# A change to a kernel

A Trainium2 kernel in raw Bass. Each change is traced through the code before it is run; then its result is given, and at the end why.

## The inputs

From the reference program:

~~~python
D_MODEL = 1024
BATCH = 1
SEQ = 256
DEPTH = 4
CHUNK = 64
Q_BLOCK = 128
N_MIXERS = 3
RMS_EPS = 1e-6
NEG_INF = -1e30
SB_HEADS = 16
SB_HEAD_DIM = 64
MLA_HEADS = 16
MLA_NOPE = 64
MLA_ROPE = 32
MLA_V = 64
MLA_Q_RANK = 384
MLA_KV_RANK = 256
ROPE_THETA = 10000.0
SWA_Q_HEADS = 16
SWA_KV_HEADS = 4
SWA_HEAD_DIM = 64
SWA_WINDOW = 128
SWA_WINDOW_CHUNKS = SWA_WINDOW // CHUNK
SWA_KEYS = SWA_WINDOW_CHUNKS * CHUNK
REL_BUCKETS = 32
REL_MAX_DIST = 128
FFN_HIDDEN = -(-8 * D_MODEL // (3 * 256)) * 256
N_SB = (DEPTH + 2) // 3
N_MLA = (DEPTH + 1) // 3
N_SWA = DEPTH // 3
kernel_name = 'interleaved_stickbreak_mla_swa_sink_trunk'
_drawn_inputs = setup_inputs
def setup_inputs(seed: int = 0) -> dict:
    key = jax.random.key(seed)
    ks = iter(jax.random.split(key, 32))
    def w(shape, fan_in):
        return jax.random.normal(next(ks), shape, jnp.float32) * fan_in ** -0.5
    def gain(shape):
        return 1.0 + 0.02 * jax.random.normal(next(ks), shape, jnp.float32)
    def small(shape, s=0.02):
        return s * jax.random.normal(next(ks), shape, jnp.float32)
    D = D_MODEL
    swa_qkv_w = (SWA_Q_HEADS + 2 * SWA_KV_HEADS) * SWA_HEAD_DIM
    return {
        'x': jax.random.normal(next(ks), (BATCH, SEQ, D), jnp.float32),
        'attn_norm': gain((DEPTH, D)),
        'ffn_norm': gain((DEPTH, D)),
        'final_norm': gain((D,)),
        'rel_bias': small((REL_BUCKETS, SWA_Q_HEADS), 0.5),
        'sb_w_qkv': w((N_SB, D, 3 * SB_HEADS * SB_HEAD_DIM), D),
        'sb_w_o': w((N_SB, SB_HEADS * SB_HEAD_DIM, D), SB_HEADS * SB_HEAD_DIM),
        'mla_w_down': w((N_MLA, D, MLA_Q_RANK + MLA_KV_RANK + MLA_ROPE), D),
        'mla_q_norm': gain((N_MLA, MLA_Q_RANK)),
        'mla_kv_norm': gain((N_MLA, MLA_KV_RANK)),
        'mla_w_uq': w((N_MLA, MLA_Q_RANK, MLA_HEADS * (MLA_NOPE + MLA_ROPE)), MLA_Q_RANK),
        'mla_w_ukv': w((N_MLA, MLA_KV_RANK, MLA_HEADS * (MLA_NOPE + MLA_V)), MLA_KV_RANK),
        'mla_w_o': w((N_MLA, MLA_HEADS * MLA_V, D), MLA_HEADS * MLA_V),
        'swa_w_qkv': w((N_SWA, D, swa_qkv_w), D),
        'swa_b_qkv': small((N_SWA, swa_qkv_w)),
        'swa_sinks': small((N_SWA, SWA_Q_HEADS), 0.5),
        'swa_w_o': w((N_SWA, SWA_Q_HEADS * SWA_HEAD_DIM, D), SWA_Q_HEADS * SWA_HEAD_DIM),
        'swa_b_o': small((N_SWA, D)),
        'ffn_w_gate': w((DEPTH, D, FFN_HIDDEN), D),
        'ffn_w_up': w((DEPTH, D, FFN_HIDDEN), D),
        'ffn_w_down': w((DEPTH, FFN_HIDDEN, D), FFN_HIDDEN),
    }
def setup_inputs(seed=0):
    import zlib
    import numpy as np
    out = dict(_drawn_inputs(seed))
    spreads = {}
    factors = {'final_norm': 9.047,
     'mla_q_norm': 8.0,
     'mla_kv_norm': 8.0,
     'swa_b_qkv': 21.956,
     'swa_sinks': 64.0,
     'swa_b_o': 22.312,
     'rel_bias': 6.766}
    for name, (base, spread) in spreads.items():
        noise = np.random.default_rng([zlib.crc32(name.encode()), seed]).standard_normal(out[name].shape)
        drawn = base * np.exp(spread * noise) if base else spread * noise
        out[name] = __import__('jax').numpy.asarray(drawn.astype(out[name].dtype))
    for name, factor in factors.items():
        out[name] = (out[name] * factor).astype(out[name].dtype)
    return out
~~~

## The kernel

This version passes the check below. Parts that the changes do not touch are left out, as marked.

~~~python
import math
from collections import namedtuple
from contextlib import ExitStack
import numpy as np
import concourse.bass as bass
from concourse import mybir
FP32 = mybir.dt.float32
FP32R = mybir.dt.float32r
BF16 = mybir.dt.bfloat16
ALU = mybir.AluOpType
ACT = mybir.ActivationFunctionType
AX_X = mybir.AxisListType.X
P = 128
D = 1024
SEQ = 256
DEPTH = 4
CHUNK = 64
HEADS = 16
HD = 64
KT = D // P
PAIRS = KT // 2
PAIRS_OF_HEADS = HEADS // 2
FFN = -(-8 * D // (3 * 256)) * 256
FFN_CHUNKS = FFN // 256
FFN_T = FFN // P
# ... lines 26 to 29 left out
SB_SCALE = HD ** -0.5
MLA_SCALE = (HD + ROPE) ** -0.5
SWA_SCALE = HD ** -0.5
# ... lines 33 to 41 left out
GATE_BANKS, UP_BANKS, DOWN_BANKS, OUT_LAST_BANK = (0, 2), (4, 6), (2, 3), 3
# ... lines 43 to 54 left out
PIECES = [(u, c * UNIT // n, (c + 1) * UNIT // n) for u, n in enumerate((4, 4, 2)) for c in range(n)]
SHARED = 8 * HEADS * SEQ + 8 * D + 20 * SEQ
# ... lines 57 to 74 left out
def trunk(nc, w, x_in, consts, gains, bv, rel_rows, rel_scratch, out):
    ctx = ExitStack()
    with ctx:
# ... lines 78 to 82 left out
        w_hi = [sb(f"w_hi{i}", [P, UNIT], FP32R) for i in range(SPLIT_SLOTS)]
        w_lo = [sb(f"w_lo{i}", [P, UNIT], FP32R) for i in range(SPLIT_SLOTS)]
        x = sb("x", [P, KT, SEQ])
        x_split = sb("x_split", [P, KT, 2, SEQ], FP32R)
        x_hi, x_lo = x_split[:, :, 0, :], x_split[:, :, 1, :]
        shared = -(-nc.sbuf_base // 32) * 32
        sb("shared", [P, SHARED // 4])
        def placed(name, shape, dt, at):
            return nc.alloc_sbuf_tensor_at(name, shape, dt, offset=shared + at)
# ... lines 92 to 99 stand in the diff
        soft_at = -(-nc.sbuf_base // 32) * 32
        sb("soft", [P, 2, 768])
        soft_split = nc.alloc_sbuf_tensor_at("soft_split", [P, 2, 768], FP32R, offset=soft_at)
        turned = nc.alloc_sbuf_tensor_at("turned", [P, 2, 768], FP32, offset=soft_at)
        neg_sums = sb("neg_sums", [P, 2 * P], FP32R)
        neg_tri, neg_one = neg_sums[:, 0:P], neg_sums[:, P:2 * P]
        scratch = sb("scratch", [P, 6 * 512])
        table = sb("table", [P, C_TABLE])
        vec = sb("vec", [P, G_WIDTH])
# ... lines 109 to 112 left out
        ident_b = sb("ident_b", [P, P], BF16)
# ... lines 114 to 116 left out
        ss = sb("ss", [P, 2, SEQ])
# ... lines 118 to 126 left out
        bank = [two_banks[i // 2][:, 512 * (i % 2):512 * (i % 2) + 512] for i in range(8)]
# ... lines 128 to 132 left out
        lat_hi, lat_lo = o_hi, o_lo
# ... lines 134 to 151 left out
        def both(t):
            return t.unsqueeze(1).to_broadcast([P, 2, SEQ])
        def out_pair(j):
            return x[:, 2 * j:2 * j + 2, :]
        late_squares = (ss[:, 1, :], rope_k[:, :])
        last_squares = scratch[:, 5 * 512:5 * 512 + SEQ]
        def own(h):
            return slice(HD * h, HD * h + HD)
        def others(h):
            return own(1 - h)
        def head_blocks(v):
            return v.rearrange("p (h b q) -> p h b q", h=2, b=2)
        def window_q(r):
            return q_all[:, 2 * r:2 * r + 2, :].rearrange("p a s -> p (a s)").rearrange(
# ... lines 166 to 168 left out
        def window_weights(g):
            return q_all[:, 8 + 2 * (g % 4):10 + 2 * (g % 4), :].rearrange("p a s -> p (a s)")
# ... lines 171 to 191 left out
        cast_done = sem("cast_done")
        lut_summed = sem("lut_summed")
        lut_copied = sem("lut_copied")
        lut_stored = sem("lut_stored")
        rel_loaded = sem("rel_loaded")
        squared = sem("squared")
        two_squared = sem("two_squared")
        scaled = sem("scaled")
        out_ready = sem("out_ready")
        out_stored = sem("out_stored")
        def signals(tag, names):
            return namedtuple(f"Signals_{tag}", names)(*(sem(f"{n}_{tag}") for n in names.split()))
# ... lines 204 to 215 stand in the diff
            return w_hi[slot][:, t * n:(t + 1) * n], w_lo[slot][:, t * n:(t + 1) * n]
        block = ctx.enter_context(nc.Block())
        @block.sync
        def _(sp):
            def piece(i):
                u, first, last = PIECES[i]
                sp.dma_start(raw[u][:, first:last], w[u, :, first:last]).then_inc(piece_loaded[i], 16)
            sp.dma_start(x[:, 0:4, :], x_in[:, 0:4, :]).then_inc(x_loaded[0], 16)
# ... lines 224 to 240 left out
        def _(pool):
# ... lines 242 to 246 left out
            def masks():
                pool.wait_ge(one_loaded, 16)
                pool.tensor_copy(ident_b[:, :], ident).then_inc(cast_done, 1)
                pool.wait_ge(masks_loaded, 16)
                pool.tensor_copy(mask_b[:, :], scratch[:, 0:MASKS]).then_inc(cast_done, 1)
            def model_squares(n):
                tiles = KT if n < NORMS - 1 else KT - 1
                for k in range(tiles):
                    if n % 2 and k >= 6:
                        pool.wait_ge(two_squared, n // 2 * 2 + k - 5)
                        dst = sq_sum if k == 6 else ss[:, 0, :]
# ... lines 258 to 260 left out
                        else:
                            ins.then_inc(norm.ss, 1)
# ... lines 263 to 265 left out
                    elif n < NORMS - 1:
                        pool.wait_ge(norm.lo, 8 * n + (KT if n % 2 and k >= 4 else k + 1))
                    else:
                        pool.wait_ge(norm.x_new, 8 * (n - 1) + k + 1)
                    dst = sq_sum if k == 0 else sq
                    step(pool.tensor_tensor(dst[:, :], x[:, k, :], x[:, k, :], ALU.mult))
                    if k == tiles - 1:
                        pool.tensor_tensor(ss[:, 0, :], sq_sum[:, :], sq[:, :], ALU.add).then_inc(norm.ss, 1)
                    elif k:
                        step(pool.tensor_tensor(sq_sum[:, :], sq_sum[:, :], sq[:, :], ALU.add))
                    if n == NORMS - 1:
                        pool.tensor_scalar(x[:, k, :], x[:, k, :], gain(n, k), 1.0, ALU.mult,
                                           ALU.mult).then_inc(scaled, 1)
            def ffn_products(i):
                f, past = ffn, FFN_CHUNKS * i
                for c in range(FFN_CHUNKS):
                    gate, value = ffn_buf(c, 1), ffn_buf(c, 2)
                    pool.wait_ge(f.silu, past + c + 1)
                    pool.tensor_tensor(gate, gate, both(rstd[:, 0:SEQ]), ALU.mult).then_inc(f.scaled, 1)
                    pool.wait_ge(f.scaled, past + c + 1)
                    pool.wait_ge(f.u_new, past + c + 1)
                    pool.tensor_tensor(value, gate, value, ALU.mult).then_inc(f.hid, 1)
            def latent_squares():
                c = latent
                m = mixer[1]
                pool.wait_ge(norm.rstd, 2 + 1)
                pool.tensor_tensor(rope_k[:, :], rstd[:, 0:SEQ], table[:, C_KROPE:C_KROPE + SEQ],
                                   ALU.mult).then_inc(m.rope_tab, 1)
                for count, (half, tiles) in enumerate(((1, range(KV_TILE, KV_TILE + KVR_T)),
                                                       (0, range(Q_TILE, Q_TILE + QR_T)))):
                    for k in tiles:
                        pool.wait_ge(c.c_new, k // 2 + 1)
                        dst = sq_sum if k == tiles[0] else sq
                        step(pool.tensor_tensor(dst[:, 0:SEQ], lat[:, k, :], lat[:, k, :], ALU.mult))
                        if k == tiles[-1]:
                            pool.tensor_tensor(ss[:, half, :], sq_sum[:, 0:SEQ], sq[:, 0:SEQ],
                                               ALU.add).then_inc(c.ss, 1)
                            pool.wait_ge(c.ss, count + 1)
                        elif k > tiles[0]:
                            step(pool.tensor_tensor(sq_sum[:, 0:SEQ], sq_sum[:, 0:SEQ], sq[:, 0:SEQ], ALU.add))
            def mla_products():
                m = mixer[1]
                for p in range(PAIRS_OF_HEADS):
                    pool.wait_ge(m.inv_new, p + 1)
                    pr, s = mla_weights(p), small[:, p % 4, :]
                    for a in range(2):
# ... lines 312 to 328 stand in the diff
                    pool.wait_ge(m.r_new, g + 1)
                    pr = buf(g % 4, 512).rearrange("p (c s) -> p c s", c=4)
                    r = small[:, g % 4, 12:16].unsqueeze(2).to_broadcast([P, 4, P])
                    pool.tensor_tensor(pr, pr, r, ALU.mult).then_inc(m.p_new, 1)
            def relative_bias():
                pool.wait_ge(lut_copied, 1)
                rows = rel_lut[:, :].unsqueeze(1).to_broadcast([16, CHUNK, 192])
                pool.dma_start(rel_scratch, rows).then_inc(lut_stored, 16)
                pool.wait_ge(lut_stored, 16)
                for a in range(2):
                    src = bass.AP(rel_scratch.tensor, a * CHUNK * 192 + CHUNK - 1,
                                  [[191, CHUNK], [2 * CHUNK * 192, GROUPS], [1, P]])
                    pool.dma_start(rel_bias[HD * a:HD * a + HD, :, :], src).then_inc(rel_loaded, 16)
            for i in range(DEPTH):
# ... lines 343 to 350 stand in the diff
                    latent_squares()
                    mla_products()
                elif i == 2:
                    swa_products()
                model_squares(2 * i + 1)
                ffn_products(i)
            model_squares(NORMS - 1)
        @block.scalar
        def _(act):
# ... lines 360 to 364 left out
            def split(u):
# ... lines 366 to 370 left out
                act.activation(w_hi[slot][:, :], raw[slot][:, :], ACT.Copy).then_inc(hi_done, 1)
            def split_piece(i):
                u, first, last = PIECES[i]
                act.wait_ge(piece_loaded[i], 16)
                act.activation(w_hi[u][:, first:last], raw[u][:, first:last],
                               ACT.Copy).then_inc(hi_done if last == UNIT else piece_hi, 1)
            def norm_hi(n, k):
                if n:
                    act.wait_ge(norm.x_new, 8 * (n - 1) + k + 1)
                act.activation(x_hi[:, k, :], x[:, k, :], ACT.Identity, scale=gain(n, k)).then_inc(norm.hi, 1)
            def first_guess(s, count, first, last):
                act.wait_ge(s.ms, count)
                t = step(act.activation(guess[:, first:last], ms[:, first:last], ACT.Ln))
                act.wait_ge(act_step, t)
                act.activation(guess[:, first:last], guess[:, first:last], ACT.Exp, scale=-0.5).then_inc(s.guess, 1)
# ... lines 386 to 395 left out
            def value_half(m, b_used, n, half):
                act.wait_ge(unit_used, b_used)
                act.wait_ge(norm.rstd, n + 1)
                for t in range(2):
                    act.activation(v_all[:, t, 512 * half:512 * half + 512], bank[SB_V_BANKS[half][t]][:, :],
                                   ACT.Identity, scale=rstd[:, SEQ + t:SEQ + t + 1]).then_inc(m.v_new, 1)
            def stick_breaking(i):
                m, b, n = mixer[i], MIXER_BASE[i], 2 * i
                split(b + 3)
                first_guess(norm, n + 1, 0, SEQ + TOKEN_SUMS[n])
                split(b + 4)
                value_half(m, b + 2, n, 0)
                split(b + 5)
                value_half(m, b + 4, n, 1)
# ... lines 410 to 418 stand in the diff
                    act.wait_ge(one_loaded, 16)
# ... lines 420 to 426 stand in the diff
                    act.wait_ge(act_step, t)
                    act.activation(e, e, ACT.Ln, bias=1.0).then_inc(m.ln, 1)
                def weights(p):
                    act.wait_ge(m.sums, p + 1)
                    act.activation(buf(2, 768), two_banks[p % 2][:, 0:768], ACT.Exp).then_inc(m.att, 1)
                def out_hi(p):
                    act.wait_ge(m.av, p + 1)
                    act.activation(o_hi[:, p, :], bank[6 + p % 2][:, 0:SEQ], ACT.Copy).then_inc(m.o_hi, 1)
                for p in range(KT):
# ... lines 436 to 438 left out
                    if p < KT - 1:
                        split(b + 8 + p)
                        qk_hi(p + 1)
# ... lines 442 to 444 left out
            def latent_attention(i):
                m, b, n, c = mixer[i], MIXER_BASE[i], 2 * i, latent
# ... lines 447 to 451 left out
                first_guess(norm, n + 1, 0, SEQ + TOKEN_SUMS[n])
# ... lines 453 to 459 left out
                act.activation(k_all[HD:P, 0, :], bank[0][HD:P, 0:SEQ], ACT.Copy).then_inc(m.krope_new, 1)
                act.wait_ge(m.krope_new, 1)
                act.dma_start(k_all[HD:P, 1:HEADS, :],
                              k_all[HD:P, 0:1, :].to_broadcast([HD, HEADS - 1, SEQ])).then_inc(m.kfill, 16)
                split(b + 5)
                def value_part(t, half):
# ... lines 466 to 469 left out
                    act.activation(v_all[:, t, 512 * half:512 * half + 512], bank[MLA_V_BANKS[2 * t + half]][:, :],
                                   ACT.Identity, scale=rstd_c[:, 512 + t:513 + t]).then_inc(m.v_new, 1)
# ... lines 472 to 479 left out
                def exps(p):
# ... lines 481 to 484 left out
                    for late, keys in enumerate((slice(0, P), slice(P, 384))):
                        for a in range(2):
                            act.activation(pr[:, a, keys], lg[:, a, keys], ACT.Exp,
                                           bias=s[:, 4 + 2 * late + a:5 + 2 * late + a],
                                           scale=MLA_SCALE).then_inc(m.exp_new, 1)
                def copy_pt(p):
                    act.wait_ge(m.pt, p + 1)
                    if p >= 2:
                        act.wait_ge(m.av, p - 1)
                    act.activation(mla_turned(p), two_banks[3][:, :].rearrange("p (a s) -> p a s", a=2)[:, :, 0:384],
                                   ACT.Copy).then_inc(m.pt_new, 1)
                def out_hi(p):
                    act.wait_ge(m.av, p + 1)
                    act.activation(o_hi[:, p, :], mla_out(p)[:, 0:SEQ], ACT.Copy).then_inc(m.o_hi, 1)
# ... lines 499 to 512 left out
            def window_attention(i):
                m, b, n = mixer[i], MIXER_BASE[i], 2 * i
                def biased(t):
                    for a in range(2):
                        act.wait_ge(m.q_tmp, t + 1)
                        tile = (8 + a) if t == 0 else 2 * (t - 1) + a
                        dst = k_all[:, a, :].rearrange("p (c s) -> p c s", c=4) if t == 0 else window_q(t - 1)[:, :, a, :]
                        src = buf(4 + t % 2, 512)[:, a * SEQ:(a + 1) * SEQ].rearrange("p (c s) -> p c s", c=4)
                        act.activation(dst, src, ACT.Identity,
# ... lines 522 to 532 left out
                def copy_pt(g):
                    act.wait_ge(m.pt, g + 1)
                    if g >= 4:
                        act.wait_ge(m.av, g - 3)
                    pt, to = bank[6 + g % 2], window_weights(g)
                    act.activation(to[0:HD, 0:P], pt[0:HD, 0:P], ACT.Copy).then_inc(m.pt_new, 1)
                    act.activation(to[:, P:512], pt[:, P:512], ACT.Copy).then_inc(m.pt_new, 1)
                def out_hi(r):
                    act.wait_ge(m.av, 2 * r + 2)
                    act.activation(o_hi[:, 2 * r:2 * r + 2, :], pair(r), ACT.Copy).then_inc(m.o_hi, 1)
                split(b + 3)
                first_guess(norm, n + 1, 0, SEQ + TOKEN_SUMS[n])
# ... lines 545 to 575 left out
            def swiglu(i):
                f, b, n, past = ffn, FFN_BASE[i], 2 * i + 1, FFN_CHUNKS * i
                def gate_half(c):
# ... lines 579 to 581 left out
                    act.activation(ffn_buf(c, 0), halves(GATE_BANKS[c % 2], 1), ACT.Copy).then_inc(f.g_part, 1)
                def up_half(c):
# ... lines 584 to 586 left out
                    act.activation(ffn_buf(c, 2), halves(UP_BANKS[c % 2], 1), ACT.Copy).then_inc(f.u_part, 1)
# ... lines 588 to 592 left out
                def hid_hi_part(c):
                    act.wait_ge(f.hid, past + c + 1)
                    act.activation(hid_split[:, 2 * c:2 * c + 2, 0, :], ffn_buf(c, 2), ACT.Copy).then_inc(f.hi, 1)
                for c in range(FFN_CHUNKS):
                    gate_half(c)
                    if c == 0:
# ... lines 599 to 601 left out
                        first_guess(norm, n + 1, 0, SEQ + TOKEN_SUMS[n])
# ... lines 603 to 614 left out
                for _, is_split, e in DOWN_EVENTS:
                    if is_split:
                        split(b + DOWN_UNIT + e + SPLIT_SLOTS)
                    elif i < DEPTH - 1:
                        norm_hi(n + 1, e)
                    elif e == KT - 1:
                        act.wait_ge(norm.x_new, 8 * n + KT)
# ... lines 622 to 643 left out
            first_guess(norm, NORMS, 0, SEQ)
        @block.vector
        def _(dve):
# ... lines 647 to 651 left out
            def split(u):
# ... lines 653 to 656 left out
                dve.tensor_tensor(w_lo[slot][:, :], raw[slot][:, :], w_hi[slot][:, :].bitcast(FP32),
                                  ALU.subtract).then_inc(lo_done, 1)
            def split_quarter(u, q):
# ... lines 660 to 662 left out
                ins = dve.tensor_tensor(w_lo[slot][:, cols], raw[slot][:, cols], w_hi[slot][:, cols].bitcast(FP32),
                                        ALU.subtract)
                if q == 3:
                    ins.then_inc(lo_done, 1)
            def split_piece(i):
                u, first, last = PIECES[i]
# ... lines 669 to 672 left out
                dve.tensor_tensor(w_lo[u][:, first:last], raw[u][:, first:last],
                                  w_hi[u][:, first:last].bitcast(FP32),
                                  ALU.subtract).then_inc(lo_done if last == UNIT else piece_lo, 1)
            def norm_lo(n, k):
                dve.wait_ge(norm.hi, 8 * n + k + 1)
                dve.scalar_tensor_tensor(x_lo[:, k, :], x[:, k, :], gain(n, k), x_hi[:, k, :].bitcast(FP32),
                                         ALU.mult, ALU.subtract).then_inc(norm.lo, 1)
            def refine(s, count, first, last, dst):
                dve.wait_ge(s.guess, count)
                g, v, r = guess[:, first:last], ms[:, first:last], dst[:, first:last]
                step(dve.tensor_tensor(r, g, g, ALU.mult))
                step(dve.scalar_tensor_tensor(r, r, -0.5, v, ALU.mult, ALU.mult))
                dve.scalar_tensor_tensor(r, r, 1.5, g, ALU.add, ALU.mult).then_inc(s.rstd, 1)
                dve.wait_ge(s.rstd, count)
            def mean_square(n):
                width = SEQ + TOKEN_SUMS[n]
                dve.wait_ge(norm.sums, n + 1)
                dve.tensor_scalar(ms[:, 0:width], bank[6][:, 0:width], 1.0 / D, EPS, ALU.mult,
                                  ALU.add).then_inc(norm.ms, 1)
            def model_rstd(n):
                mean_square(n)
                refine(norm, n + 1, 0, SEQ + TOKEN_SUMS[n], rstd)
            R = rstd[:, 0:SEQ]
            def out_projection(i):
                u, n = FFN_BASE[i] - 4, 2 * i + 1
                def add(t):
                    if t == 6:
                        dve.wait_ge(norm.six, i + 1)
                    else:
                        dve.wait_ge(unit_used, u + t // 2 + 1)
                    src = bank[OUT_LAST_BANK][:, 0:SEQ] if t == 7 else pair(4 + t // 2 % 2)[:, t % 2, :]
                    if i == 2:
                        dve.scalar_tensor_tensor(x[:, t, :], src, vec[:, G_BO + t:G_BO + t + 1], x[:, t, :], ALU.add,
                                                 ALU.add).then_inc(norm.x_new, 1)
                    else:
                        dve.tensor_tensor(x[:, t, :], src, x[:, t, :], ALU.add).then_inc(norm.x_new, 1)
# ... lines 709 to 726 left out
            def out_lo(m, dst, src, hi):
                dve.tensor_tensor(dst, src, hi.bitcast(FP32), ALU.subtract).then_inc(m.o_lo, 1)
            def stick_breaking(i):
                m, b, n = mixer[i], MIXER_BASE[i], 2 * i
                mean_square(n)
                split(b + 3)
                refine(norm, n + 1, 0, SEQ + TOKEN_SUMS[n], rstd)
                for u in range(b + 4, b + 7):
                    split(u)
# ... lines 736 to 753 stand in the diff
                    dve.wait_ge(lut_summed, 1)
                    dve.tensor_copy(rel_lut[:, :], bank[7][0:16, 0:192]).then_inc(lut_copied, 1)
                for p in range(KT):
                    split(b + 7 + p)
                    dve.wait_ge(m.ln, p + 1)
                    for dst in (sp_hi, buf(1, 768)):
                        dve.scalar_tensor_tensor(dst, two_banks[p % 2][:, 0:768], 0.0, buf(0, 768),
                                                 ALU.max, ALU.add).then_inc(m.softplus, 1)
                    if p < KT - 1:
                        qk(p + 1)
                    dve.wait_ge(m.softplus, 2 * p + 2)
                    dve.tensor_tensor(sp_lo, buf(1, 768), sp_hi.bitcast(FP32), ALU.subtract).then_inc(m.sp_lo, 1)
                    if p < KT - 1:
                        qk_low(p + 1)
                    if p > 0:
                        dve.wait_ge(m.o_hi, p)
                        out_lo(m, o_lo[:, p - 1, :], bank[6 + (p - 1) % 2][:, 0:SEQ], o_hi[:, p - 1, :])
                dve.wait_ge(m.o_hi, KT)
                out_lo(m, o_lo[:, KT - 1, :], bank[6 + (KT - 1) % 2][:, 0:SEQ], o_hi[:, KT - 1, :])
                out_projection(i)
            def latent_attention(i):
                m, b, n, c = mixer[i], MIXER_BASE[i], 2 * i, latent
                def latent_lo(k, count):
                    dve.wait_ge(c.hi, count)
                    dve.scalar_tensor_tensor(lat_lo[:, k, :], lat[:, k, :], vec[:, G_CQ + k:G_CQ + k + 1],
                                             lat_hi[:, k, :].bitcast(FP32), ALU.mult, ALU.subtract).then_inc(c.lo, 1)
# ... lines 780 to 782 left out
                dve.tensor_tensor(lat[:, 0:2, :], pair(4), both(R), ALU.mult).then_inc(c.c_new, 1)
                dve.tensor_tensor(lat[:, Q_TILE, :], bank[5][:, SEQ:512], R, ALU.mult).then_inc(c.c_new, 1)
                dve.wait_ge(m.rope_tab, 1)
                dve.tensor_tensor(lat[:, ROT_TILE, :], bank[5][:, 0:SEQ], rope_k[:, :], ALU.mult).then_inc(m.rot_in, 1)
# ... lines 787 to 789 left out
                dve.wait_ge(c.sums, 1)
                dve.tensor_scalar(ms[:, SEQ:514], bank[7][:, 0:258], 1.0 / KV_RANK, EPS, ALU.mult,
                                  ALU.add).then_inc(c.ms, 1)
                dve.wait_ge(unit_used, b + 3)
                dve.tensor_tensor(lat[:, 4:6, :], pair(3), both(R), ALU.mult).then_inc(c.c_new, 1)
# ... lines 795 to 798 left out
                def keys(r):
# ... lines 800 to 803 left out
                    for half in range(2):
                        src = pair(4 + r)[HD * half:HD * half + HD, :, :]
                        f = rstd_c[HD * half:HD * half + HD, SEQ:512].unsqueeze(1).to_broadcast([HD, 2, SEQ])
                        dve.tensor_tensor(k_all[0:HD, 4 * r + half:4 * r + half + 3:2, :], src, f,
                                          ALU.mult).then_inc(m.k_new, 1)
                def queries(r):
# ... lines 810 to 813 left out
                    dve.tensor_tensor(q_all[:, 2 * r:2 * r + 2, :], pair(MLA_Q_BANKS[r]), both(rope_q[:, :]),
                                      ALU.mult).then_inc(m.q_new, 1)
                dve.wait_ge(c.sums, 2)
                dve.tensor_scalar(ms[:, 0:SEQ], bank[1][:, 0:SEQ], 1.0 / Q_RANK, EPS, ALU.mult,
# ... lines 818 to 821 left out
                dve.tensor_tensor(rope_q[:, :], rstd_c[:, 0:SEQ], table[:, C_QROPE:C_QROPE + SEQ],
                                  ALU.mult).then_inc(m.rope_tab, 1)
# ... lines 824 to 829 left out
                def maxima(p):
# ... lines 831 to 839 left out
                    dve.tensor_scalar(s[:, 4:8], s[:, 0:4], -MLA_SCALE, None, ALU.mult).then_inc(m.max_new, 1)
                def sums(p):
# ... lines 842 to 850 left out
                def lo(p):
                    dve.wait_ge(m.o_hi, p + 1)
                    out_lo(m, o_lo[:, p, :], mla_out(p)[:, 0:SEQ], o_hi[:, p, :])
# ... lines 854 to 857 left out
                sums(0)
# ... lines 859 to 861 left out
                sums(1)
                maxima(2)
                for p in range(PAIRS_OF_HEADS):
                    maxima(p + 3)
                    sums(p + 2)
# ... lines 867 to 876 left out
            def window_attention(i):
                m, b, n = mixer[i], MIXER_BASE[i], 2 * i
                def over_rms(t):
# ... lines 880 to 882 left out
                    dve.tensor_tensor(buf(4 + t % 2, 512).rearrange("p (a s) -> p a s", a=2), pair(SWA_BANKS[t]),
                                      both(R), ALU.mult).then_inc(m.q_tmp, 1)
                def windows():
                    dve.wait_ge(bv_loaded, 16)
                    for t in range(3):
# ... lines 888 to 892 left out
                        dve.scalar_tensor_tensor(dst, bank[t][:, 0:256], rstd[:, SEQ + t:SEQ + t + 1], bv_rows[:, :],
                                                 ALU.mult, ALU.add).then_inc(m.v_new, 1)
                def scores(g):
# ... lines 896 to 903 left out
                    bias = rel_bias[:, g, :].unsqueeze(1).to_broadcast([P, 4, P])
                    dve.scalar_tensor_tensor(sc, swa_scores(g)[:, :].rearrange("p (c s) -> p c s", c=4),
                                             SWA_SCALE, bias, ALU.mult, ALU.add).then_inc(m.s_new, 1)
# ... lines 907 to 909 left out
                    dve.tensor_scalar(s[:, 4:8], s[:, 0:4], vec[:, G_SINK + g:G_SINK + g + 1], -1.0, ALU.max,
                                      ALU.mult).then_inc(m.m_new, 1)
# ... lines 912 to 921 left out
                def lo(r):
                    dve.wait_ge(m.o_hi, r + 1)
                    out_lo(m, o_lo[:, 2 * r:2 * r + 2, :], pair(r), o_hi[:, 2 * r:2 * r + 2, :])
# ... lines 925 to 958 left out
            def swiglu(i):
# ... lines 960 to 964 left out
                def gate_scaled(c):
                    dve.wait_ge(f.g_free, past + c + 1)
                    dve.tensor_tensor(ffn_buf(c, 0), ffn_buf(c, 0), both(R), ALU.mult).then_inc(f.g_new, 1)
# ... lines 968 to 971 left out
                def hid_lo_part(c):
                    dve.wait_ge(f.hi, past + c + 1)
                    dve.tensor_tensor(hid_split[:, 2 * c:2 * c + 2, 1, :], ffn_buf(c, 2),
                                      hid_split[:, 2 * c:2 * c + 2, 0, :].bitcast(FP32), ALU.subtract).then_inc(f.lo, 1)
                for c in range(FFN_CHUNKS):
                    gate_sum(c)
                    if c == 0:
# ... lines 979 to 982 left out
                        refine(norm, n + 1, 0, SEQ + TOKEN_SUMS[n], rstd)
# ... lines 984 to 993 left out
                def add(t):
# ... lines 995 to 1000 left out
                    dve.tensor_tensor(x[:, t, :], halves[:, 0, :], x[:, t, :], ALU.add).then_inc(norm.x_new, 1)
# ... lines 1002 to 1008 left out
            dve.memset(k_all[:, 0:2, :], 0.0).then_inc(zeros_set, 1)
# ... lines 1010 to 1025 left out
            for j in range(PAIRS):
                dve.tensor_tensor(out_pair(j), out_pair(j), both(R), ALU.mult).then_inc(out_ready, 1)
        @block.tensor
        def _(pe):
            pe.wait_ge(zeros_set, 1)
            for _ in range(WARM_UP):
                pe.matmul(bank[7][:, 0:SEQ], k_all[:, 0, 0:P], k_all[:, 1, :], start=True, stop=True)
            def moving_weights(dst, wt, xt, first, last):
                (wh, wl), (xh, xl) = wt, xt
                for n, (a, v) in enumerate(((xh, wh), (xl, wh), (xh, wl))):
                    ins = pe.matmul(dst, a, v, start=first and n == 0, stop=last and n == 2, skip_group_check=True)
                return ins
            def product(dst, wt, xs, first, last):
                (wh, wl), xh, xl = wt, xs[:, 0, :], xs[:, 1, :]
                pe.matmul(dst, wh, xh, start=first, stop=False, skip_group_check=True)
                pe.matmul(dst, wh, xl, start=False, stop=False, skip_group_check=True)
                return pe.matmul(dst, wl, xh, start=False, stop=last, skip_group_check=True)
            def high_halves(b, wt, xs, first):
                return pe.matmul(pair(b), wt[0], xs, start=first, stop=False, skip_group_check=True)
            def low_half(b, wt, xs, last):
                return pe.matmul(pair(b)[:, 1, :], wt[1], xs[:, 0, :], start=False, stop=last, skip_group_check=True)
# ... lines 1047 to 1060 left out
            def model_sums(n):
                if n == 0:
                    pe.wait_ge(one_loaded, 16)
                pe.wait_ge(norm.ss, n + 1)
                last = pe.matmul(bank[6][:, 0:SEQ], ones, ss[:, 0, :], start=True, stop=n < NORMS - 1)
# ... lines 1066 to 1068 left out
                for t, first in enumerate((0, P, CHUNK)[:TOKEN_SUMS[n]]):
                    last = pe.matmul(bank[6][:, SEQ + t:SEQ + t + 1], ss[:, 0, first:first + P], ones[:, 0:1],
                                     start=True, stop=True)
                last.then_inc(norm.sums, 1)
            def o_tile(k):
                return o_split[:, k, :, :]
            def out_part(i, j, tiles):
# ... lines 1076 to 1078 left out
                part(u, 4 + j, o_tile, tiles, mixer[i].o_lo, lambda k: k // per_count + 1)
            def out_rest(i):
                done, u = 16 * i, FFN_BASE[i] - 2
                pe.wait_ge(norm.x_new, done + 2)
                two_tiles(u, 4, o_tile)
                pe.wait_ge(lo_done, u + 2)
                pe.wait_ge(norm.x_new, done + 4)
                for k in range(KT):
                    last = product(bank[5][:, 0:SEQ], w_tile((u + 1) % 3, k), o_tile(k), k == 0, k == KT - 1)
                last.then_inc(norm.six, 1)
# ... lines 1089 to 1092 left out
            def head_rows(h):
                return slice(HD * (h % 2), HD * (h % 2) + HD)
            def weighted_values(h, dst, first, second):
                cols = slice(HD * h, HD * h + HD)
                pe.matmul(dst[head_rows(h), 0:SEQ], v_all[:, 0, cols], first, start=True, stop=False,
                          skip_group_check=True)
                return pe.matmul(dst[head_rows(h), P:SEQ], v_all[:, 1, cols], second, start=False, stop=True,
                                 skip_group_check=True)
            def stick_breaking(i):
                m, b, n = mixer[i], MIXER_BASE[i], 2 * i
                for half in range(2):
                    for kq in range(2):
# ... lines 1105 to 1107 left out
                        for k in range(4):
                            kk = 4 * kq + k
# ... lines 1110 to 1114 left out
                            if half == 0:
                                pe.wait_ge(norm.lo, 8 * n + kk + 1)
                            for t in range(2):
                                xt = tuple(v[:, kk, t * P:(t + 1) * P] for v in (x_hi, x_lo))
                                last = moving_weights(bank[SB_V_BANKS[half][t]][:, :], w_tile(u % 3, k, 512), xt, kk == 0,
                                                        kk == KT - 1)
                        last.then_inc(unit_used, 1)
                        if half == 0 and kq == 1:
                            model_sums(n)
                def qk(p, tiles=range(KT)):
                    if tiles[0] == 0:
                        if p >= 2:
                            pe.wait_ge(m.qk_new, 2 * p - 2)
                        pe.wait_ge(lo_done, b + 4 + p + 1)
                    part(b + 4 + p, 4 + p % 2, x_tile, tiles)
# ... lines 1130 to 1155 stand in the diff
                    if i == p == 0:
                        pe.wait_ge(neg_tri_done, 1)
                    for low, done, count in ((0, m.softplus, 2 * p + 2), (1, m.sp_lo, p + 1)):
                        pe.wait_ge(done, count)
                        sp = soft_split[:, low, :]
                        pe.matmul(early, neg_tri, sp[:, 0:512], start=False, stop=False, skip_group_check=True)
                        pe.matmul(late, neg_tri, sp[:, 512:768], start=False, stop=low == 1, skip_group_check=True)
                        last = pe.matmul(head_blocks(early)[:, :, 1, :], neg_one, sp[:, 512:768], start=False,
                                         stop=low == 1, skip_group_check=True)
                    last.then_inc(m.sums, 1)
                def values(p):
                    if p >= 2:
                        pe.wait_ge(m.o_lo, p - 1)
                    pe.wait_ge(m.att, p + 1)
# ... lines 1170 to 1173 left out
                    last.then_inc(m.av, 1)
                pe.wait_ge(m.v_new, 2)
                qk(0)
                if i == 0:
                    pe.wait_ge(rel_in_loaded, 16)
                    pe.wait_ge(table_loaded, 16)
                    pe.wait_ge(cast_done, 2)
# ... lines 1181 to 1183 left out
                for p in range(KT):
                    if p == 1:
                        pe.wait_ge(m.v_new, 4)
# ... lines 1187 to 1193 left out
                    elif p == KT - 2:
# ... lines 1195 to 1205 left out
            def latent_attention(i):
                m, b, n, c = mixer[i], MIXER_BASE[i], 2 * i, latent
                for t in range(3):
                    two_tiles(b + t, MLA_DOWN_BANKS[t], x_tile, norm.lo if t == 0 else None, 8 * n)
# ... lines 1210 to 1213 left out
                def latent_sums(half, b_, tokens):
                    pe.matmul(bank[b_][:, 0:SEQ], ones, ss[:, half, :], start=True, stop=True)
                    return [pe.matmul(bank[b_][:, SEQ + t:SEQ + t + 1], ss[:, half, t * P:(t + 1) * P],
# ... lines 1217 to 1219 left out
                pe.wait_ge(c.ss, 1)
                latent_sums(1, 7, (0, 1)).then_inc(c.sums, 1)
# ... lines 1222 to 1235 left out
                for t in range(2):
                    for half in range(2):
# ... lines 1238 to 1244 left out
                        if t == half == 0:
                            pe.wait_ge(c.ss, 2)
                            pe.matmul(bank[1][:, 0:SEQ], ones, ss[:, 0, :], start=True, stop=True).then_inc(c.sums, 1)
                def queries(r):
                    if r < 4:
                        pe.wait_ge(m.v_new, r + 1)
                    elif r == 6:
# ... lines 1252 to 1254 left out
                    for t in range(2 * r * QR_T, 2 * (r + 1) * QR_T):
# ... lines 1256 to 1264 left out
                        elif a and k == QR_T - 1:
                            last.then_inc(m.q_part, 1)
                def logits(p):
# ... lines 1268 to 1275 left out
                    for a in range(2):
                        h, z = 2 * p + a, mla_scores(p)[:, a, :]
                        for first in (CHUNK, SEQ + CHUNK):
                            pe.matmul(z[:, first:first + CHUNK], ident_b[:, :], mla_mask[:, first:first + CHUNK],
                                      start=first == CHUNK, stop=False, skip_group_check=True)
                        pe.matmul(z[:, 0:P], q_all[:, h, 0:P], k_all[:, h, 0:P], start=False, stop=False,
                                  skip_group_check=True)
                        last = pe.matmul(z[:, P:384], q_all[:, h, P:SEQ], k_all[:, h, :], start=False, stop=True,
                                         skip_group_check=True)
# ... lines 1285 to 1296 left out
                def values(p):
                    if p >= 2:
                        pe.wait_ge(m.o_lo, p - 1)
                    elif p >= 0:
# ... lines 1301 to 1304 left out
                    for first, cols in ((0, slice(0, SEQ)), (P, slice(SEQ, 384))):
                        for a in range(2):
                            h = 2 * p + a
                            last = pe.matmul(mla_out(p)[head_rows(h), first:SEQ],
                                             v_all[:, first // P, HD * h:HD * h + HD], mla_turned(p)[:, a, cols],
                                             start=first == 0, stop=first > 0, skip_group_check=True)
                    last.then_inc(m.av, 1)
# ... lines 1312 to 1319 left out
                for p in range(PAIRS_OF_HEADS):
# ... lines 1321 to 1328 left out
                    elif p == 6:
                        out_part(i, 1, range(0, 4))
                    elif p == 7:
# ... lines 1332 to 1338 left out
            def window_attention(i):
                m, b, n = mixer[i], MIXER_BASE[i], 2 * i
                two_tiles(b, SWA_BANKS[0], x_tile, norm.lo, 8 * n)
# ... lines 1342 to 1369 left out
                def transposes(g):
# ... lines 1371 to 1373 left out
                    elif g == 0:
                        pe.wait_ge(norm.ms, n + 1)
# ... lines 1376 to 1380 left out
                def values(r):
# ... lines 1382 to 1384 left out
                    for c in range(4):
                        for h in range(2):
# ... lines 1387 to 1394 left out
                            if c == 3:
                                last.then_inc(m.av, 1)
# ... lines 1397 to 1408 left out
                pe.wait_ge(m.v_new, 3)
# ... lines 1410 to 1433 left out
            def swiglu(i):
                f, b, n, past = ffn, FFN_BASE[i], 2 * i + 1, FFN_CHUNKS * i
                def two_halves(u, first_bank, runs, new):
                    pe.wait_ge(lo_done, u + 1)
                    for run in runs:
                        for k in run:
                            if new:
                                pe.wait_ge(norm.lo, 8 * n + k + 1)
# ... lines 1442 to 1449 left out
                for c in range(FFN_CHUNKS):
# ... lines 1451 to 1455 left out
                    elif c == 1:
                        pe.wait_ge(norm.ms, n + 1)
                    two_halves(b + 2 * c + 1, UP_BANKS[c % 2], (range(KT),), False)
                pe.wait_ge(f.g_free, past + FFN_CHUNKS - 1)
                for t in range(KT):
                    if t >= 2:
                        pe.wait_ge(norm.x_new, 8 * n + t - 1)
                    first = t * FFN_T
# ... lines 1464 to 1600 left out
~~~

## The check

Each version is built for the chip and then run in the instruction-level simulator with its race detector on. The run must end, and the outputs must be finite and agree with the reference within bounds. A version can fail by a data race, a semaphore race, a deadlock, NaN or inf, wrong values, a read of memory that it has not written, or a refusal by the build. The simulator fills memory that was never written with NaN and refuses most reads of bytes that still belong to an earlier tile. The race detector takes semaphore waits and drains, with what follows from them, as order. Queue order serves between TensorE's matmuls and transposes, except in the row-tile case below; on another engine it does not order a compute instruction's write after an earlier compute instruction's read, whatever the distance. It also counts as data races, when nothing orders them, two engines on one PSUM bank and 32-partition quadrant, reads included; two matmuls from different row tiles of one tiling mode into one bank and quadrant; and two Pool instructions in which different Q7 cores both read or both write the same 16 partitions, the cores being counted from each operand's start partition. A wait on an engine's compute instruction covers its earlier compute instructions. Most reads of SBUF or PSUM bytes last written under another tensor's name are refused, padding included.

## Change 1, to the kernel above

~~~diff
--- before.py
+++ after.py
@@ -92,8 +92,8 @@
         q_all = placed("q_all", [P, HEADS, SEQ], FP32, 0)
         k_all = placed("k_all", [P, HEADS, SEQ], FP32, 4 * HEADS * SEQ)
         v_all = placed("v_all", [P, 2, D], FP32, 8 * HEADS * SEQ)
-        q_split = placed("q_split", [P, 2, 2, SEQ], FP32R, 4 * KT * SEQ)
-        k_split = placed("k_split", [P, 2, SEQ], FP32R, 4 * HEADS * SEQ + 4 * KT * SEQ)
+        qk_both = placed("qk_both", [P, 2, SEQ], FP32, 0)
+        qk_split = placed("qk_split", [P, 2, 2, SEQ], FP32R, 4 * KT * SEQ)
         hid_split = placed("hid_split", [P, FFN_T, 2, SEQ], FP32R, 0)
         o_split = sb("o_split", [P, KT, 2, SEQ], FP32R)
         o_hi, o_lo = o_split[:, :, 0, :], o_split[:, :, 1, :]
@@ -204,12 +204,12 @@
         norm = signals("norm", "six x_new hi lo ss sums ms guess rstd")
         latent = signals("lat", "c_new hi lo ss sums ms guess rstd")
         mixer = [
-            signals("m0", "v_new qk_new q_zero k_hi q_hi k_lo q_lo z ln softplus sp_lo sums att av o_hi o_lo"),
+            signals("m0", "v_new qk_new qk_hi qk_lo z_half z ln softplus sp_lo sums att av o_hi o_lo"),
             signals("m1", "q_part q_new rope_tab rot_in krope_sum krope_new kfill k_part k_new v_part v_new logits max_new "
                           "exp_new sum_new inv_new p_new pt pt_new av o_hi o_lo"),
             signals("m2", "q_tmp q_new v_new v_part logits s_new s_max m_new exp_new sink_new r_new p_new pt pt_new av "
                           "o_hi o_lo"),
-            signals("m3", "v_new qk_new q_zero k_hi q_hi k_lo q_lo z ln softplus sp_lo sums att av o_hi o_lo"),
+            signals("m3", "v_new qk_new qk_hi qk_lo z_half z ln softplus sp_lo sums att av o_hi o_lo"),
         ]
         ffn = signals("ffn", "g_part g_free g_new u_part u_new silu scaled hid hi lo acc")
         def w_tile(slot, t, n=P):
@@ -312,17 +312,6 @@
                         for late, keys in enumerate((slice(0, P), slice(P, 384))):
                             pool.tensor_scalar(pr[:, a, keys], pr[:, a, keys], s[:, 12 + 2 * late + a:13 + 2 * late + a],
                                                1.0, ALU.mult, ALU.mult).then_inc(m.p_new, 1)
-            def query_zeros(i):
-                if i:
-                    pool.wait_ge(norm.x_new, 16 * i)
-                pool.wait_ge(norm.ss, 2 * i + 1)
-                if i == 0:
-                    pool.wait_ge(cast_done, 2)
-                for h in range(2):
-                    if h:
-                        pool.wait_ge(mixer[i].q_zero, 1)
-                    pool.memset(q_split[others(h), :, h, :].bitcast(FP32), 0.0).then_inc(mixer[i].q_zero, 1)
-                pool.wait_ge(mixer[i].q_zero, 2)
             def swa_products():
                 m = mixer[2]
                 for g in range(GROUPS):
@@ -343,8 +332,6 @@
                 model_squares(2 * i)
                 if i == 0:
                     masks()
-                if i % 3 == 0:
-                    query_zeros(i)
                 if i == 0:
                     relative_bias()
                 if i == 1:
@@ -410,9 +397,7 @@
                 split(b + 6)
                 def qk_hi(p):
                     act.wait_ge(m.qk_new, 2 * p + 2)
-                    act.activation(k_split[:, 0, :], k_all[:, p, :], ACT.Copy).then_inc(m.k_hi, 1)
-                    for h in range(2):
-                        act.activation(q_split[own(h), 0, h, :], q_all[own(h), p, :], ACT.Copy).then_inc(m.q_hi, 1)
+                    act.activation(qk_split[:, 0, :, :], qk_both[:, :, :], ACT.Copy).then_inc(m.qk_hi, 1)
                 qk_hi(0)
                 split(b + 7)
                 if i == 0:
@@ -420,7 +405,7 @@
                     act.activation(neg_sums[:, :], table[:, C_NEGTRI:C_NEGTRI + 2 * P], ACT.Copy).then_inc(neg_tri_done, 1)
                 def soft(p):
                     e, z = buf(0, 768), two_banks[p % 2][:, 0:768]
-                    act.wait_ge(m.z, p + 1)
+                    act.wait_ge(m.z, 2 * p + 2)
                     t = step(act.activation(e, z, ACT.Abs))
                     act.wait_ge(act_step, t)
                     t = step(act.activation(e, e, ACT.Exp, scale=-1.0))
@@ -736,18 +721,14 @@
                 def qk(p):
                     dve.wait_ge(unit_used, b + 5 + p)
                     src = bank[4 + p % 2]
-                    dve.scalar_tensor_tensor(q_all[:, p, :], src[:, 0:SEQ], SB_SCALE, R, ALU.mult,
+                    dve.scalar_tensor_tensor(qk_both[:, 0, :], src[:, 0:SEQ], SB_SCALE, R, ALU.mult,
                                              ALU.mult).then_inc(m.qk_new, 1)
-                    dve.tensor_tensor(k_all[:, p, :], src[:, SEQ:512], R, ALU.mult).then_inc(m.qk_new, 1)
+                    dve.tensor_tensor(qk_both[:, 1, :], src[:, SEQ:512], R, ALU.mult).then_inc(m.qk_new, 1)
                 sp_hi, sp_lo = soft_split[:, 0, :], soft_split[:, 1, :]
                 def qk_low(p):
-                    dve.wait_ge(m.k_hi, p + 1)
-                    dve.tensor_tensor(k_split[:, 1, :], k_all[:, p, :], k_split[:, 0, :].bitcast(FP32),
-                                      ALU.subtract).then_inc(m.k_lo, 1)
-                    for h in range(2):
-                        dve.wait_ge(m.q_hi, 2 * p + h + 1)
-                        dve.tensor_tensor(q_split[own(h), 1, h, :], q_all[own(h), p, :],
-                                          q_split[own(h), 0, h, :].bitcast(FP32), ALU.subtract).then_inc(m.q_lo, 1)
+                    dve.wait_ge(m.qk_hi, p + 1)
+                    dve.tensor_tensor(qk_split[:, 1, :, :], qk_both[:, :, :], qk_split[:, 0, :, :].bitcast(FP32),
+                                      ALU.subtract).then_inc(m.qk_lo, 1)
                 qk(0)
                 qk_low(0)
                 if i == 0:
@@ -1130,26 +1111,33 @@
                 def score_banks(p):
                     return bank[2 * (p % 2)], bank[2 * (p % 2) + 1][:, 0:SEQ]
                 def logits(p):
-                    early, late = score_banks(p)
+                    early, late = bank[2 * (p % 2)], bank[2 * (p % 2) + 1]
                     mask = head_blocks(mask_b[:, 0:512])[:, :, 0, :]
                     pe.matmul(head_blocks(early)[:, :, 0, :], ident_b[:, :], mask, start=True, stop=False,
                               skip_group_check=True)
-                    pe.matmul(late, ident_b[:, :], mask, start=True, stop=False, skip_group_check=True)
-                    if p == 0:
-                        pe.wait_ge(m.q_zero, 2)
-                    for key_low, query_low in ((0, 0), (1, 0), (0, 1)):
-                        if query_low:
-                            pe.wait_ge(m.q_lo, 2 * p + 2)
-                        elif key_low:
-                            pe.wait_ge(m.k_lo, p + 1)
-                        else:
-                            pe.wait_ge(m.q_hi, 2 * p + 2)
-                            pe.wait_ge(m.k_hi, p + 1)
-                        kk, qq = k_split[:, key_low, :], q_split[:, query_low, :, :]
-                        pe.matmul(early, kk[:, 0:P], qq.rearrange("p h s -> p (h s)"), start=False, stop=query_low == 1,
-                                  skip_group_check=True)
-                        last = pe.matmul(late, kk[:, P:SEQ], qq[:, :, P:SEQ], start=False, stop=query_low == 1,
+                    pe.matmul(late[:, 0:SEQ], ident_b[:, :], mask, start=True, stop=False, skip_group_check=True)
+                    def early_keys(h, key_low, query_low):
+                        return pe.matmul(early[:, SEQ * h:SEQ * h + SEQ], qk_split[own(h), key_low, 1, 0:P],
+                                         qk_split[own(h), query_low, 0, :], start=False, stop=query_low == 1,
                                          skip_group_check=True)
+                    def late_keys(h, key_low, query_low):
+                        twice = qk_split[own(h), query_low, 0, P:SEQ].unsqueeze(1).to_broadcast([HD, 2, P])
+                        spots = late[:, :].rearrange("p (d h q) -> p d h q", d=2, h=2)[:, :, h, :]
+                        return pe.matmul(spots, qk_split[own(h), key_low, 1, P:SEQ], twice, start=False,
+                                         stop=query_low == 1, skip_group_check=True)
+                    pe.wait_ge(m.qk_hi, p + 1)
+                    for first in range(2):
+                        if first:
+                            pe.wait_ge(m.z_half, 2 * p + 2)
+                        for key_low, query_low in ((0, 0), (1, 0), (0, 1)):
+                            if key_low and not first:
+                                pe.wait_ge(m.qk_lo, p + 1)
+                            one = early_keys(first, key_low, query_low)
+                            last = late_keys(1 - first, key_low, query_low)
+                        if not first:
+                            one.then_inc(m.z_half, 1)
+                            last.then_inc(m.z_half, 1)
+                    one.then_inc(m.z, 1)
                     last.then_inc(m.z, 1)
                 def keep_sums(p):
                     early, late = score_banks(p)
~~~

### Trace

1. Hunks in order.
- Placement: `q_split`, `k_split` go; `qk_both` [P,2,256] FP32 at offset 0 and `qk_split` [P,2,2,256] FP32R at `4*KT*SEQ` come.
- Signals: m0, m3 lose `q_zero k_hi q_hi k_lo q_lo`, gain `qk_hi qk_lo z_half`.
- Pool: `query_zeros` and its call are removed, with their waits.
- ACT `qk_hi`: one copy `qk_both` to `qk_split[:, 0]`.
- ACT `soft`: waits `m.z >= 2p+2`.
- DVE `qk`: writes `qk_both` on every p; `qk_low`: one subtraction into `qk_split[:, 1]`.
- PE `logits`: K=64 matmuls from row tiles `own(0)`, `own(1)` into banks `2(p%2)` and `2(p%2)+1`; the late bank is now written over 512 columns; `z_half`, two increments of `z`.

2. Placement. `qk_both` takes bytes 0 to 2047, `qk_split` bytes 8192 to 12287 (4·8·256 = 8192, size 2·2·256·4 = 4096). Both lie inside `q_all` and `hid_split`; no growth. Both are written in full under their own names before any read: `qk(p)` writes both halves of `qk_both`, ACT writes `qk_split[:, 0]`, DVE `qk_split[:, 1]`, all 128 partitions. In layer 0 the region is read earlier only as `k_all[:, 0:2]` at 16384, which does not overlap.

3. Is `qk_both`, now one buffer, rewritten under a reader? Readers in trip p: ACT `qk_hi(p)` and DVE `qk_low(p)`. The next writer is DVE `qk(p+1)`. `qk_low(p)` waits `m.qk_hi >= p+1`, so the ACT read is complete before DVE goes on; that side is closed. The DVE read in `qk_low(p)` against the DVE write in `qk(p+1)` needs a chain, as queue order does not serve. Chain: `qk_low(p)` increments `qk_lo` to p+1; PE `logits(p)` waits for it at `key_low and not first`; later matmuls bring `z` to 2p+2; ACT `soft(p)` waits for that and increments `ln` to p+1; DVE waits `m.ln >= p+1` in trip p before `qk(p + 1)`. For p=0: qk_lo 1, z 2, ln 1, then `qk(1)`. For p=6: qk_lo 7, z 14, ln 7, then `qk(7)`. `dve.wait_ge(m.ln, p + 1)` closes it.

4. Is `qk_split` rewritten under PE? ACT `qk_hi(p+1)` waits `qk_new >= 2p+4`, given by `qk(p+1)`, which follows `ln >= p+1` and so `z >= 2p+2`: every matmul of `logits(p)` is done, and `qk_low(p)`'s read of the high half lies before that. `qk_low(p+1)` follows the same `ln` wait. Both writes are ordered.

5. Semaphore counts. `z_half` gains 2 a trip: 2, 4, …, 16; the wait is 2p+2. `z` likewise, and `soft` waits 2p+2. All increments come from matmuls, and the Trainium skill, "TensorE: Matmul & The Clock Gate", states that matmuls start and end in program order; each wait also asks for the full count, so only one set of increments meets it. PE waiting on its own earlier matmuls cannot block. `qk_hi` and `qk_lo` count 1 a trip with waits p+1. No cycle: `qk_lo` p+1 needs only `qk_hi` p+1.

6. Row tiles within the K=64 matmuls. Every output covers 128 partitions, so all four quadrants. With `first`=0: `early_keys(0)` (rows 0–63) writes the early bank, `late_keys(1)` (rows 64–127) the late bank. With `first`=1 they swap. Each bank thus sees both row tiles, separated by `pe.wait_ge(m.z_half, 2 * p + 2)`, which covers the last matmul of each tile into each bank. Within a phase each bank has one row tile. This is the hazard named in the Trainium skill, "PSUM — Partial Sum Buffer", and the wait closes it.

7. Neighbours of another tiling mode. The mask matmuls before and the `keep_sums` matmuls after are K=128. The check counts row-tile conflicts within one tiling mode, and the K=128 ones share a single row tile. `keep_sums(p)` also waits `softplus >= 2p+2`, which follows `z`. Does queue order hold from the mask matmul to `late_keys(1, 0, 0)`, whose tile starts at row 64? Only `pe.wait_ge(m.qk_hi, p + 1)` stands between them, and its chain does not pass through the mask matmul. The check's conflict rule is worded for one tiling mode, which leaves this pair outside it; some risk stays. The passing `values` paths show column tiles only. Reuse of banks from `logits(p-2)`: its K=64 writes precede `z`, `ln`, `softplus`, which PE waited for in `keep_sums(p-2)`.

8. Accumulation. The first mask matmul clears the early bank's bits and writes columns 0–127 and 256–383. `early_keys(h, 0, 0)` adds there and overwrites columns 128–255 or 384–511, where bits are clear; the later two terms add. In the late bank the mask sets columns 0–255 as (h, q). `spots` for h covers 128h to 128h+127 and 256+128h onward, matching the mask layout at d=0. The d=1 copy lands on cleared bits in columns 256–511, overwrites, and is read by nobody in the printed lines: `soft` and `weights` read `two_banks[p % 2][:, 0:768]`. Do columns 256–511 of banks 1 and 3 hold live data? Any other engine or group there would already have collided with the bank's use and its `start=True`. The values equal the old ones: a K=64 product over `own(h)` replaces K=128 with the other head zeroed. Indices agree: `qk_split[rows, hi/lo, 1]` is the key, `[rows, hi/lo, 0]` the query; terms hi·hi, lo·hi, hi·lo are kept.

9. Operand legality. Both operands start at partition 64h, so the tile position matches; outputs start at partition 0, N=256, within one bank. `twice` is a float32r moving operand with a step of 0; duplicated to reach 256 columns. Whether float32r matmuls accept K=64 row tiles or a zero-step moving operand, the Trainium skill does not say. DVE `qk_low` has both SBUF inputs at partition 0. The FP32R destinations are written by ACT Copy and DVE subtract, which round.

10. Waits lost with `query_zeros`. On PE: `q_zero >= 2`, which carried `norm.x_new`, `norm.ss` and `cast_done >= 2`. PE keeps `pe.wait_ge(cast_done, 2)` at i == 0 before the loop, so `ident_b` and `mask_b` are covered. For layer 3, the write over `hid_split` bytes follows `unit_used >= b+5`, after all down matmuls on PE. On Pool: `relative_bias` now follows `masks()` without waits on `norm.ss` and `cast_done`; it touches `rel_lut`, `rel_scratch`, `rel_bias`, guarded by `lut_copied` and `lut_stored`. At i=3, `model_squares(7)` rewrites `sq_sum`, `sq`, `ss[:, 0]` without Pool's own `norm.ss >= 7` wait; its first write waits `norm.lo >= 57`, which follows `x_new`, the out projection and PE's `norm.ss` wait in `model_sums(6)`. That chain covers it; i=0 to `model_squares(1)` is the same with 9.

11. Stale names. Layer 1 reads `q_all` over bytes last written as `qk_both` and `qk_split`; `queries(r)` writes `q_all[:, 2r:2r+2, :]` in full first. Layer 2 follows layer 1's full writes of `q_all`. Whether left-out lines still name a removed signal cannot be seen.

12. Weighing. No printed line yields a certain fault. The riskiest new access is the second row tile's write into each score bank, closed by `pe.wait_ge(m.z_half, 2 * p + 2)`; next is the single `qk_both`, closed by the `m.ln` wait. What remains possible is a build refusal of the float32r row-tiled or broadcast matmul, then a race report between the mask matmul and the K=64 tile. The forecast is a pass.

Verdict before the run: it passes the check (chance of passing: 66 in 100).

### Result

The version passed the check. It also gave the right result on a Trainium2 chip.

## Why change 1 passed

A near version failed with a data race:

~~~text
PsumBankConflict: PSUM bank conflict (core 0): PE WRITE(banks0) and the earlier PE WRITE(banks0) both use PSUM bank 0, partitions 0-31, and nothing orders them: the earlier instruction is PE instruction #181 and engine PE is only synchronized with PE instructions through #153. PSUM collision: two Tensor Engine matmuls from different row tiles (stationary operands at SBUF partitions 0 and 64, tiling mode 64x128) write the same PSUM bank quadrant (partitions 0-127 and 0-127) without ordering. The PE array runs different row tiles of one tiling mode concurrently; on trn2 this is NRT error 1004 (PSUM_COLLISION) at 4 or more fp32 columns per matmul and silently wrong sums at 1-2 columns.
[cut]
~~~

From that version to this one (the hunks that bear on the fault; one other is left out):

~~~diff
--- before.py
+++ after.py
@@ -205,10 +205,10 @@
         latent = signals("lat", "c_new hi lo ss sums ms guess rstd")
         mixer = [
-            signals("m0", "v_new qk_new qk_hi qk_lo z ln softplus sp_lo sums att av o_hi o_lo"),
+            signals("m0", "v_new qk_new qk_hi qk_lo z_half z ln softplus sp_lo sums att av o_hi o_lo"),
             signals("m1", "q_part q_new rope_tab rot_in krope_sum krope_new kfill k_part k_new v_part v_new logits max_new "
                           "exp_new sum_new inv_new p_new pt pt_new av o_hi o_lo"),
             signals("m2", "q_tmp q_new v_new v_part logits s_new s_max m_new exp_new sink_new r_new p_new pt pt_new av "
                           "o_hi o_lo"),
-            signals("m3", "v_new qk_new qk_hi qk_lo z ln softplus sp_lo sums att av o_hi o_lo"),
+            signals("m3", "v_new qk_new qk_hi qk_lo z_half z ln softplus sp_lo sums att av o_hi o_lo"),
         ]
         ffn = signals("ffn", "g_part g_free g_new u_part u_new silu scaled hid hi lo acc")
@@ -1127,11 +1127,16 @@
                                          stop=query_low == 1, skip_group_check=True)
                     pe.wait_ge(m.qk_hi, p + 1)
-                    for key_low, query_low in ((0, 0), (1, 0), (0, 1)):
-                        if key_low:
-                            pe.wait_ge(m.qk_lo, p + 1)
-                        early_keys(0, key_low, query_low)
-                        late_keys(1, key_low, query_low)
-                        early_keys(1, key_low, query_low)
-                        last = late_keys(0, key_low, query_low)
+                    for first in range(2):
+                        if first:
+                            pe.wait_ge(m.z_half, 2 * p + 2)
+                        for key_low, query_low in ((0, 0), (1, 0), (0, 1)):
+                            if key_low and not first:
+                                pe.wait_ge(m.qk_lo, p + 1)
+                            one = early_keys(first, key_low, query_low)
+                            last = late_keys(1 - first, key_low, query_low)
+                        if not first:
+                            one.then_inc(m.z_half, 1)
+                            last.then_inc(m.z_half, 1)
+                    one.then_inc(m.z, 1)
                     last.then_inc(m.z, 1)
                 def keep_sums(p):
~~~

The riskiest place is PE `logits`. The change replaces K=128 matmuls, which share one row tile, with K=64 matmuls on `own(0)` and `own(1)`. Each writes all 128 partitions, and each score bank is written by both tiles. The Trainium skill, "PSUM — Partial Sum Buffer", says two row tiles may not write one bank at once and that software must order them. The message gives the same rule and the same error, 1004.

The near version issued `early_keys(0, ...)`, `late_keys(1, ...)`, `early_keys(1, ...)`, `late_keys(0, ...)` with no wait between the two writes into `early`. At p=0 `early` is bank 0, and the message names bank 0 with stationary operands at partitions 0 and 64. The pair is likely `early_keys(0, 0, 0)` as #181 and `early_keys(1, 0, 0)`.

The passing version keeps one row tile per bank in each phase: 3 matmuls from tile 0 into `early`, 3 from tile 64 into `late`, then the swap. The last matmul into each bank increments `z_half`, and `pe.wait_ge(m.z_half, 2 * p + 2)` (2 at p=0, 16 at p=7) holds the second phase until both are complete.

The single `qk_both` is rewritten by `qk(p + 1)` only after `dve.wait_ge(m.ln, p + 1)`, which follows `qk_lo` through `z`.

The trace in hindsight. Step 6 decided it. Step 11 is false twice: "last written as `qk_both` and `qk_split`" and "Layer 2 follows layer 1's full writes"; each FFN writes `hid_split`, bytes 0 to 45055, in between. Step 7's "Only `pe.wait_ge(m.qk_hi, p + 1)` stands between them" omits the matmul `early_keys(0, 0, 0)`. Step 7's "column tiles only" and step 10's "after all down matmuls" rest on left-out lines; step 9's "which round" is a guess. Step 8's "would already have collided" is too strong: `start=True` clears bits and not data, so a finished result in columns 256–511, read under a wait, could have stood beside the old matmuls; only the left-out lines can show that there is none. The build accepted the float32r K=64 tiles and the zero-step `twice`, the detector reported no race between the mask matmul and the K=64 tile, and the chip run gave right values.

To carry over. When a change splits a K=128 matmul into row tiles, list for each PSUM bank which row tiles write it. Check that a semaphore wait that covers the earlier tile's last matmul into that bank, or an explicit drain, comes before the other tile's first, where the two are of one tiling mode and share a quadrant.
